# A change to a kernel

A Trainium2 kernel in raw Bass. Each change is traced through the code before it is run; then its result is given, and at the end why.

## The inputs

From the reference program:

~~~python
D_MODEL = 1024
BATCH = 1
SEQ = 256
DEPTH = 2
MIX_WIDTH = D_MODEL
GM_HEADS = 4
GM_WIDTH = MIX_WIDTH // 2
GM_HEAD_DIM = GM_WIDTH // GM_HEADS
GM_CHUNK = 128
GLA_HEADS = 4
GLA_WIDTH = MIX_WIDTH - GM_WIDTH
GLA_DV = GLA_WIDTH // GLA_HEADS
GLA_KEY_WIDTH = GLA_WIDTH // 2
GLA_DK = GLA_KEY_WIDTH // GLA_HEADS
GLA_GATE_RANK = 16
GLA_TAU = 16.0
GLA_CHUNK = 64
IN_COLS = 2 * GM_WIDTH + 2 * GLA_KEY_WIDTH + 2 * GLA_WIDTH + GLA_GATE_RANK
D_FF = 2816
N_EXPERTS = 8
TOP_K = 2
D_FF_EXPERT = 3584
N_DENSE = (DEPTH + 1) // 2
N_MOE = DEPTH // 2
LN_EPS = 1e-5
RMS_EPS = 1e-6
DEEPNORM_ALPHA = (2 * DEPTH) ** 0.25
DEEPNORM_BETA = (8 * DEPTH) ** -0.25
GRID_W = 64
HEAD_DIM = 64
A_HEADS = 8
A_KV_HEADS = 2
B_HEADS = 8
B_KV_HEADS = 2
C_HEADS = D_MODEL // HEAD_DIM
Q_BLOCK = 128
WINDOW = 128
NA_KH = 8
NA_KW = 16
MEM_TOKENS = 256
MEM_HEADS = 4
MEM_HEAD_DIM = D_MODEL // MEM_HEADS
D_FF_2 = 256 * ((8 * D_MODEL // 3 + 255) // 256)
ROPE_THETA = 10000.0
N_ODD = DEPTH // 2
def setup_inputs(seed=0):
    out = dict(first_inputs(seed))
    for name, value in second_inputs(seed + 1).items():
        if name != "x":
            out[name + "_2"] = value
    return out
def setup_inputs(seed=0):
    import zlib
    import numpy as np
    out = dict(_drawn_inputs(seed))
    spreads = {}
    factors = {'gm_ln_b': 8.0,
     'gla_ba': 4.957,
     'ab_q_gain_2': 8.0,
     'ab_k_gain_2': 8.0,
     'ab_sink_2': 8.0,
     'c_rpb_2': 8.0}
    for name, (base, spread) in spreads.items():
        noise = np.random.default_rng([zlib.crc32(name.encode()), seed]).standard_normal(out[name].shape)
        drawn = base * np.exp(spread * noise) if base else spread * noise
        out[name] = __import__('jax').numpy.asarray(drawn.astype(out[name].dtype))
    for name, factor in factors.items():
        out[name] = (out[name] * factor).astype(out[name].dtype)
    return out
~~~

## The kernel

This version passes the check below. Parts that the changes do not touch are left out, as marked.

~~~python
import numpy as np
import concourse.bass as bass
from concourse import mybir
P = 128
F32 = mybir.dt.float32
F32R = mybir.dt.float32r
ALU = mybir.AluOpType
ACT = mybir.ActivationFunctionType
AX = mybir.AxisListType
T = 256
TT = T // P
D = 1024
KT = D // P
DEPTH = 2
LN_EPS, RMS_EPS = 1e-5, 1e-6
ALPHA = (2.0 * DEPTH) ** 0.25
GM_HEADS, GM_DIM = 4, 128
GM_W = GM_HEADS * GM_DIM
GLA_HEADS, GLA_DV, GLA_DK, GLA_RANK, GLA_CHUNK = 4, 128, 64, 16, 64
GLA_W, GLA_KW = GLA_HEADS * GLA_DV, GLA_HEADS * GLA_DK
GLA_TAU = 16.0
NCH = T // GLA_CHUNK
D_FF, D_FFE, N_EXP = 2816, 3584, 8
FC = 256
HD = 64
H2 = HD // 2
GRID_W, NA_KH, NA_KW = 64, 8, 16
ROWS = T // GRID_W
C_HEADS = D // HD
MEM_HEADS = 4
BIAS_ROWS = ROWS + 2
NEG = -1e30
WINDOW = 128
NH = 10
PAIR, FOUR = 64, 32
SLOTS = PAIR + FOUR
FE = 512
NQ = D_FFE // FE
RING = 9
MIX_RING = 6
# ... lines 41 to 46 stand in the diff
PROB = 6
CONST = {}
def build_constants():
    cols = []
    def add(name, a):
        a = np.asarray(a, np.float32).reshape(P, -1)
        start = sum(c.shape[1] for c in cols)
        CONST[name] = (start, a.shape[1])
        cols.append(a)
    eye = np.eye(P, dtype=np.float32)
    add("identity", eye)
    q = np.arange(T).reshape(TT, P).T[:, :, None]
    add("window", np.where(np.abs(q - np.arange(T)) <= WINDOW, 0.0, NEG) * HD ** 0.5)
    w = np.arange(P)[:, None] % GRID_W
    first = np.clip(w - NA_KW // 2, 0, GRID_W - NA_KW)
    k = np.arange(GRID_W)[None]
    add("neighbours", np.where((k >= first) & (k < first + NA_KW), 0.0, NEG)[:, ::-1] * HD ** 0.5)
    t = np.arange(T)
    def angles(pos, dim):
        inv = np.float32(10000.0) ** (-np.arange(0, dim, 2, dtype=np.float32) / np.float32(dim))
        return pos.astype(np.float32)[:, None] * inv[None].astype(np.float32)
    ang_2d = np.concatenate([angles(t // GRID_W, HD // 2), angles(t % GRID_W, HD // 2)], axis=-1)
    for name, ang in (("2d", ang_2d), ("1d", angles(t, HD))):
        for f, both in (("cos", (np.cos(ang), np.cos(ang))), ("sin", (-np.sin(ang), np.sin(ang)))):
            add(f"{f}_{name}", np.concatenate(both, axis=-1).reshape(TT, P, HD).transpose(1, 0, 2))
    add("scan_keep", np.tile((np.arange(2 * T) % GLA_CHUNK != 0).astype(np.float32), (P, 1)))
    add("slot_number", np.tile(np.arange(SLOTS), (P, 1)))
    e = np.arange(N_EXP)
    add("earlier_expert", np.tile((e[None, :] < e[:, None]).astype(np.float32).reshape(1, -1), (P, 1)))
    return np.concatenate(cols, axis=1)
CONST_ARRAY = build_constants()
class Steps:
    def __init__(self, nc, name, counted, by=1):
        self.sem = nc.alloc_semaphore(name)
        self.known = counted.get(name, {})
        self.made = {}
        self.value = 0
        self.by = by
    def step(self, *keys):
        self.value += self.by
        for key in keys:
            assert key not in self.made, key
            self.made[key] = self.value
        return self.sem, self.by
    def same(self, key, made):
        self.made[key] = self.made[made]
    def at(self, *key):
        if self.known:
            return self.sem, self.known[key]
        return self.sem, 1
class Queue:
    def __init__(self, eng):
        self.eng = eng
        self.passed = {}
    def wait_ge(self, sem, value):
        if self.passed.get(sem, 0) < value:
            self.passed[sem] = value
            self.eng.wait_ge(sem, value)
class Program:
    def __init__(self, nc, a, out, counted):
        self.nc, self.a, self.out = nc, a, out
        self.pe, self.act, self.dve = Queue(nc.tensor), Queue(nc.scalar), Queue(nc.vector)
        self.pool, self.sp = Queue(nc.gpsimd), Queue(nc.sync)
        self.all_steps = {}
        self.counted = counted
        self.t = self.steps("tensor_results")
        self.rounded = self.steps("weights_rounded")
        self.s = self.steps("scalar_results")
        self.split = self.steps("weights_split")
        self.v = self.steps("vector_results")
        self.g = self.steps("gpsimd_results")
        self.landed = self.landings("landed")
        self.x_landed = [self.steps(f"x_landed{tt}", 16) for tt in range(TT)]
        self.identity_landed = self.steps("identity_landed", 16)
        self.const_landed = self.steps("consts_landed", 16)
        self.rows_landed = self.steps("param_rows_landed", 16)
        self.small_landed = {st: self.steps(f"small_landed{st}", 16) for st in (0, 2, 3, 6, 9, 10)}
        self.norm_g_landed = self.steps("norm_gain_landed", 16)
        self.gain_landed = self.steps("gains_landed", 16)
        self.stored = self.steps("stores", 16)
        self.place_memory()
        self.plan_slots()
    def steps(self, name, by=1):
        self.all_steps[name] = made = Steps(self.nc, name, self.counted, by)
        return made
    def landings(self, name):
        return [[self.steps(f"slot{i}{part}_{name}", 16) for part in ("", "h")] for i in range(RING)]
    def place_memory(self):
        nc = self.nc
        base = (nc.sbuf_base + 31) // 32 * 32
        at = [base]
        def put(name, shape, dt=F32):
            words = int(np.prod(shape[1:]))
            offset = at[0]
            at[0] += (words * 4 + 31) // 32 * 32
            return nc.alloc_sbuf_tensor_at(name, shape, dt, offset=offset)
        def over(name, shape, dt, offset):
            return nc.alloc_sbuf_tensor_at(name, shape, dt, offset=offset)
        x_at = at[0] = (at[0] + LINE - 1) // LINE * LINE
        self.x_hi = put("x_hi", [P, KT, T], F32R)
        self.x_lo = put("x_lo", [P, KT, T], F32R)
        self.rows = put("x_rows", [P, TT, D])
        gain_at = at[0]
        self.gain = put("gain_bias", [P, 2, D])
        self.consts = put("consts", [P, CONST_ARRAY.shape[1]])
        self.params = put("param_rows", [P, P])
        self.cols = put("param_cols", [P, P])
        self.pickT = put("pickT", [P, TT, P], F32R)
        self.stats = put("stats", [P, TT, 2, 6])
        self.mv = put("mean_var", [P, TT, 2])
        self.rstd = put("rstd", [P, TT])
        self.minus_half = put("minus_half", [P, 32])
        small_at = at[0]
        self.small = put("small", [P, 512])
        self.place = put("slot_of_token", [P, 3, TT, N_EXP])
        self.chosen = put("chosen", [P, TT, N_EXP])
        self.overflow = put("overflow", [P, 1], mybir.dt.int32)
        self.biggest = put("largest_count", [P, 1])
        self.sink = put("sink", [P, 8])
        self.minus_sink = put("minus_sink", [P, 8])
        self.zero = put("zero", [P, 1])
        self.gains = put("gains", [P, 2, HD])
        self.gates = put("gates", [P, TT, N_EXP])
        self.spans = put("chunk_spans", [P, 2, 6])
        self.inv = put("inverse_norms", [P, 32])
        self.vstats = put("gating_stats", [P, TT, GM_HEADS, 8])
        self.att_stats = put("softmax_stats", [P, 16, 3, TT])
        self.raw, self.part_hi, self.part_lo, self.raw_hi = ([[], []] for _ in range(4))
        at[0] = (at[0] + LINE - 1) // LINE * LINE
        for i in range(RING):
            if i == MIX_RING:
                arena = at[0]
# ... lines 179 to 185 stand in the diff
                self.part_hi[turned].append(over(f"{name}part_hi{i}", [P, SLOT], F32R, at_place(hi_at)))
        at[0] = (at[0] + LINE - 1) // LINE * LINE
        silu_at = at[0]
        self.silu = [put(f"silu{i}", [P, FC]) for i in range(2)]
        self.h = [put(f"h{i}", [P, FC]) for i in range(2)]
        self.hT = over("hT", [P, 3, P], F32, at[0])
        self.hT_hi = [put(f"hT_hi{i}", [P, 2, P], F32R) for i in range(2)]
        self.hT_lo = [put(f"hT_lo{i}", [P, 2, P], F32R) for i in range(2)]
        y0_at = at[0]
        at[0] += 9216
        end = at[0]
        assert end <= nc.sbuf_usable_end, (end, nc.sbuf_usable_end)
        self.copied = over("copied_rows", [P, TT, D], F32, x_at)
        self.y = over("y", [SLOTS, D], F32, x_at + 4 * TT * D)
        self.y_hi = over("y_hi", [SLOTS, D], F32R, x_at + 4 * TT * D + 4 * D)
        self.y_lo = over("y_lo", [SLOTS, D], F32R, y0_at)
        self.xe = [over(f"expert_in{i}", [P, KT, SLOTS], F32, gain_at + i * 4 * KT * SLOTS) for i in range(2)]
        self.xe.append(over("expert_in2", [P, KT, SLOTS], F32, y0_at + 4 * D))
        self.gained = over("gained", [P, 2, 2, TT, HD], F32, small_at)
        self.picks = over("picks", [P, 2, TT * SLOTS], F32, small_at)
        self.router_raw = over("router_raw", [P, KT, N_EXP], F32, end - 3072)
        self.router_parts = over("router_parts", [P, KT, 2, N_EXP], F32R, end - 3072 + 4 * KT * N_EXP)
        self.logits = over("router_logits", [P, 512], F32, end - 3072 + 3 * 4 * KT * N_EXP)
        self.before_me = over("tokens_before", [P, 2, P], F32, silu_at)
        def overlay(items):
            o = arena
            made, offset = {}, {}
            for name, shape, dt, same_as in items:
                words = int(np.prod(shape[1:]))
                if same_as is None:
                    offset[name] = o
                    o += (words * 4 + 31) // 32 * 32
                else:
                    offset[name] = offset[same_as]
                made[name] = over(name, shape, dt, offset[name])
            assert o <= end, (o - arena, end - arena)
            return made, offset
        self.gla, _ = overlay([
            ("k_for_chunk", [P, NCH, 2, T], F32, None), ("scoresT", [P, TT, GLA_HEADS, T], F32, None),
            ("u", [P, TT, GM_W], F32, None), ("vg", [P, TT, GM_W], F32, None),
            ("v_gla", [P, TT, GLA_W], F32, None), ("silu_g", [P, TT, GLA_W], F32, None),
            ("q_heads", [P, 2, 2, T], F32, None), ("k_inv", [P, 2, T], F32, None),
            ("log_a", [P, 2, T], F32, None), ("tmp_a", [P, 2, T], F32, None),
            ("b_cum", [P, 2, T], F32, None), ("exp_b", [P, 2, T], F32, None),
            ("ws", [P, GM_HEADS, P], F32, None), ("wsT", [P, GM_HEADS, P], F32, None),
            ("gm_g", [P, GM_W], F32, None), ("gm_b", [P, GM_W], F32, None),
            ("a_raw", [P, KT, GLA_RANK], F32, None),
            ("a_hi", [P, KT, GLA_RANK], F32R, None), ("a_lo", [P, KT, GLA_RANK], F32R, None),
            ("wa2", [GLA_RANK, GLA_KW], F32, None),
            ("cat_hi", [P, KT, T], F32R, "k_for_chunk"), ("cat_lo", [P, KT, T], F32R, "scoresT"),
            ("norm_g", [P, GLA_W], F32, "ws"),
        ])
        self.qkv, at_qkv = overlay([
            ("qT", [P, KT, T], F32, None), ("kT", [P, KT, T], F32, None), ("v_att", [P, TT, D], F32, None),
            ("p0", [P, TT, T], F32, None), ("p1", [P, TT, T], F32, None),
            ("pT0", [P, TT, T], F32, None), ("pT1", [P, TT, T], F32, None),
            ("bias", [P, C_HEADS, BIAS_ROWS, GRID_W], F32, None), ("p2", [P, TT, T], F32, None),
            ("p3", [P, TT, T], F32, None), ("p4", [P, TT, T], F32, None), ("p5", [P, TT, T], F32, None),
            ("cat_hi", [P, KT, T], F32R, "qT"), ("cat_lo", [P, KT, T], F32R, "kT"),
        ])
        self.ab, _ = overlay([
            ("qT", [P, KT, T], F32, None), ("cat_lo", [P, KT, T], F32R, None), ("kT", [P, 4, T], F32, None),
            ("proj", [P, TT, 1536], F32, None),
            ("p0", [P, TT, T], F32, None), ("p1", [P, TT, T], F32, None), ("p2", [P, TT, T], F32, None),
            ("p3", [P, TT, T], F32, None), ("p4", [P, TT, T], F32, None), ("p5", [P, TT, T], F32, None),
            ("pT0", [P, TT, T], F32, None), ("pT1", [P, TT, T], F32, None),
            ("rot0", [P, TT, 12, HD], F32, None), ("rot1", [P, TT, 12, HD], F32, None), ("scratch", [P, 2, NH, HD], F32, None),
            ("cat_hi", [P, KT, T], F32R, "qT"),
        ])
        self.mem_row, self.mem_hi, self.mem_lo = (
            over(name, [P, *shape], dt, at_qkv["bias"] + i * D * TT * 4)
            for i, (name, shape, dt) in enumerate((("mem_row", (TT, D), F32), ("mem_hi", (KT, T), F32R), ("mem_lo", (KT, T), F32R))))
        self.bank = [nc.alloc_psum_tensor(f"bank{i}", [P, 512], F32) for i in range(8)]
    def prob(self, tensors):
        return [tensors[f"p{i}"] for i in range(PROB)]
    def pick(self, e, tt):
        return self.picks[:, (e - 1) % 2, tt * SLOTS:(tt + 1) * SLOTS]
    def const(self, name):
        start, n = CONST[name]
        return self.consts[:, start:start + n]
# ... lines 266 to 310 left out
    def plan_attention(self, st, blocks, turned, wo, last_head):
        n = 2 * len(blocks)
        self.ring.square_blocks(st, [(w, c, kh) for w, c in blocks for kh in range(2)]
                                + [(wo, c, kh) for kh in range(2) for c in (0, 512)], turned)
# ... lines 315 to 323 left out
class Ring:
    def __init__(self, p, landed, rounded, split):
        self.p, self.landed, self.rounded, self.split = p, landed, rounded, split
        self.names, self.load, self.frees = [], {}, []
        self.slot, self.before = {}, {}
        self.turned = {}
    def add(self, name, load, turned=False):
        self.names.append(name)
        self.load[name] = load
        self.turned[name] = int(turned)
    def square_blocks(self, st, blocks, turned=()):
        for n, (w, col, kh) in enumerate(blocks):
            src = w[kh * 512:(kh + 1) * 512, col:col + 512].rearrange("(k p) n -> p k n", p=P)
            self.add((st, n), [("whole", src)], n in turned)
# ... lines 338 to 425 left out
    def where(self, name):
# ... lines 427 to 430 left out
        return self.p.raw[self.turned[name]][i], self.landed[i][0]
# ... lines 432 to 449 left out
    def round(self, *names):
        p = self.p
        for name in self.whole(names):
            i, t = self.slot[name], self.turned[name]
            p.act.wait_ge(*self.landed[i][0].at(name, self.load[name][-1][0]))
            p.nc.scalar.activation(p.part_hi[t][i][:, :], p.raw[t][i][:, :], ACT.Copy).then_inc(*self.rounded.step((name,)))
    def subtract(self, *names):
        p = self.p
        for name in self.whole(names):
            i, t = self.slot[name], self.turned[name]
# ... lines 460 to 472 left out
    def ready(self, name):
        self.p.pe.wait_ge(*self.split.at(name))
        i, t = self.slot[name], self.turned[name]
# ... lines 476 to 958 left out
def pe_gather_two(p, group, part):
    pe, nc = p.pe, p.nc
    first, second = group
# ... lines 962 to 964 left out
    elif first >= 2:
        pe.wait_ge(*p.v.at("added", first - 2, 1, 1))
# ... lines 967 to 972 left out
    mm.then_inc(*p.t.step(("gathered", first, part)))
# ... lines 974 to 1331 left out
def act_mem(p, st):
# ... lines 1333 to 1351 left out
    turned = lambda h: act_turned_p(p, st, pT, h)
# ... lines 1353 to 1356 left out
    turned(0)
    soft(1)
    soft(2)
    turned(1)
# ... lines 1361 to 1363 left out
    turned(2)
# ... lines 1365 to 1367 left out
    turned(3)
# ... lines 1369 to 1387 left out
        nc.scalar.activation(x, x, ACT.Copy, scale=alpha).then_inc(*p.s.step(("total", n)))
# ... lines 1389 to 1734 left out
def dve_ab(p, st):
# ... lines 1736 to 1755 left out
    def rotate(kind, tt):
# ... lines 1757 to 1767 left out
        made.then_inc(*p.v.step(("turned", st, kind, tt)))
        dve.wait_ge(*p.v.at("turned", st, kind, tt))
# ... lines 1770 to 1830 left out
def dve_router(p, st):
# ... lines 1832 to 1837 left out
    first = sm[:, 32:48].rearrange("p (t e) -> p t e", t=TT)
# ... lines 1839 to 1859 left out
    for i in range(2):
        nc.vector.tensor_scalar(first, rank, float(i), None, ALU.is_equal).then_inc(*p.v.step(("is_rank", i)))
        dve.wait_ge(*p.v.at("is_rank", i))
        nc.vector.tensor_tensor(prod, first, logit, ALU.mult).then_inc(*p.v.step(("rank_logit", i)))
# ... lines 1864 to 1886 left out
    nc.vector.tensor_scalar(first, rank, 0.0, None, ALU.is_equal).then_inc(*p.v.step(("is_first",)))
    nc.vector.tensor_scalar(prod, rank, 1.0, None, ALU.is_equal).then_inc(*p.v.step(("is_second",)))
    for tt in range(TT):
        dve.wait_ge(*p.v.at("is_second"))
        nc.vector.tensor_scalar(first[:, tt, :], first[:, tt, :], top[:, tt:tt + 1], None, ALU.mult).then_inc(
            *p.v.step(("first_gate", tt)))
        dve.wait_ge(*p.v.at("first_gate", tt))
        made = nc.vector.scalar_tensor_tensor(out=p.gates[:, tt, :], in0=prod[:, tt, :], scalar=top[:, 2 + tt:3 + tt],
                                              in1=first[:, tt, :], op0=ALU.mult, op1=ALU.add)
    made.then_inc(*p.v.step(("gates",)))
def dve_pick(p, e, first):
# ... lines 1898 to 1900 left out
    for tt in range(TT):
        made = nc.vector.tensor_scalar(p.pick(e, tt), p.const("slot_number"),
                                       p.place[:, (first + e // N_EXP) % 3, tt, e % N_EXP:e % N_EXP + 1], None, ALU.is_equal)
    made.then_inc(*p.v.step(("pick", e)))
def dve_experts(p, st, count, first=0, following=None):
    dve, nc = p.dve, p.nc
    def add(e, halves=range(TT)):
        if e == 0 and first == 0:
# ... lines 1909 to 1937 left out
    for q in range(count * NQ):
# ... lines 1939 to 1960 left out
        for coming in gathered_in(e, count) if c == 2 else ():
            dve_pick(p, coming, first)
# ... lines 1963 to 2122 left out
        kind, which = p.stages[st][:2]
# ... lines 2124 to 2135 left out
        kind, which = p.stages[st][:2]
# ... lines 2137 to 2148 left out
        kind, which = p.stages[st][:2]
# ... lines 2150 to 2161 left out
        kind, which = p.stages[st][:2]
# ... lines 2163 to 2187 left out
def experts_again(p, st):
# ... lines 2189 to 2207 left out
    with nc.If(more > 0):
# ... lines 2209 to 2226 left out
        dve_experts(p, st, 2 * N_EXP, first=1)
# ... lines 2228 to 2247 left out
    before, behind = range(0, moe), range(moe + 1, len(p.stages))
# ... lines 2249 to 2336 left out
~~~

## The check

Each version is built for the chip and then run in the instruction-level simulator with its race detector on. The run must end, and the outputs must be finite and agree with the reference within bounds. A version can fail by a data race, a semaphore race, a deadlock, NaN or inf, wrong values, a read of memory that it has not written, or a refusal by the build. The simulator fills memory that was never written with NaN and refuses most reads of bytes that still belong to an earlier tile.

## Change 1, to the kernel above

~~~diff
--- before.py
+++ after.py
@@ -41,6 +41,7 @@
 SLOT = 2048
 LINE = 128
 APART = 64
+TURNED_AT = 32
 NFF = D_FF // FC
 AHEAD = 4
 PAIRS = [(i, i + 1) for i in range(0, C_HEADS, 2)]
@@ -179,7 +180,7 @@
             raw_at, hi_at = at[0], at[0] + 4 * SLOT + APART
             at[0] = hi_at + 4 * SLOT + APART
             for name, turned in (("", 0), ("turned_", 1)):
-                at_place = lambda first: first + (x_at + turned * APART - first) % LINE
+                at_place = lambda first: first + (x_at + turned * TURNED_AT - first) % LINE
                 self.raw[turned].append(over(f"{name}raw{i}", [P, SLOT], F32, at_place(raw_at)))
                 self.part_lo[turned].append(over(f"{name}part_lo{i}", [P, SLOT], F32R, at_place(raw_at)))
                 self.raw_hi[turned].append(over(f"{name}raw_hi{i}", [P, SLOT], F32, at_place(hi_at)))
~~~

### Trace

1. The diff in order.
   - Hunk 1 adds the constant `TURNED_AT = 32`. It touches no memory itself.
   - Hunk 2 changes `at_place` from `x_at + turned * APART - first` to `x_at + turned * TURNED_AT - first`. This moves the turned aliases of each of the nine ring slots (`turned_raw`, `turned_part_lo`, `turned_raw_hi`, `turned_part_hi`). Untouched are the slot pitch, built from `APART` = 64, and every semaphore, PSUM bank and shape.

2. Which residues are involved? `x_at` is rounded up to `LINE` = 128, and `at[0]` is rounded likewise before the ring loop. Let A be the first slot's address, so A mod 128 = 0. A tensor takes 4 * 2048 = 8192 bytes, or 64 lines.

3. Slot 0 in the old version. `raw_at` = A and `hi_at` = A + 8256, residue 64.
   - Not turned: raw is A to A+8192. Hi adds (0 - 64) % 128 = 64, giving A+8320 to A+16512.
   - Turned: raw adds 64, giving A+64 to A+8256. Hi adds 0, giving A+8256 to A+16448.
   - The next `at[0]` is A + 8256 + 8192 + 64 = A+16512, so both forms fit exactly.

4. Slot 0 in the new version.
   - Turned raw adds 32: A+32 to A+8224, still below `hi_at`.
   - Turned hi adds (32 - 64) % 128 = 96: A+8352 to A+16544.
   - The slot ends at A+16512, so the last 32 bytes, eight fp32 words per partition, lie beyond it.

5. Does the next slot begin there? 16512 = 129 * 128, so slot 1 has residue 0 and its plain `raw1` starts at A+16512 with no shift. The bytes A+16512 to A+16544 are therefore both the tail of `turned_part_hi0` and words 0 to 7 of `raw1`. A turned slot 1 has its raw at A+16544 and just misses them. The pitch keeps the residue, so a middle slot such as 4 repeats this against slot 5. Slot 5 spills into the start of slot 6. If `arena` is taken at i = 6 as the printed `arena = at[0]` says, the spill also hits the first overlay tensor (`k_for_chunk` or `qT`). Slot 8 ends at A + 9 * 16512, already a multiple of 128, so its spill hits `silu0` and `before_me`.

6. Are those tail bytes really used? `round` runs `activation(p.part_hi[t][i][:, :], p.raw[t][i][:, :], ACT.Copy)` over all 2048 words, so a turned block writes its tail. `square_blocks` loads 4 k-groups by 512 columns, which is 2048 words, so the last eight words are real weights and the first eight words of the neighbour are real too.

7. Could every neighbour of a turned block be turned? `self.add((st, n), [("whole", src)], n in turned)` marks individual block numbers with default `()`, so stages mix both forms. The callers' sets are left out, as is the slot allocator. A transition from a turned block to a plain one in the adjacent slot needs only the end of a turned run, and blocks such as `wo` or feed-forward weights follow. Even a turned tenant in slot 5 beside the arena suffices.

8. Does any wait order the pair? `round` waits on `self.landed[i][0]` for its own slot only. Landing semaphores are separate per slot (`slot{i}{part}_{name}`). The purpose of the ring is to load slot i+1 while slot i is being rounded, split or read. The DMA that fills `raw{i+1}` and ScalarE's write of `turned_part_hi{i}` thus have no printed order between them. PE reads of that tail are gated by `ready(name)` on the `split` of that name, which does not mention the neighbour's load. The Trainium skill's DMA page makes the completion semaphore the ordering available, and the neighbour's is not awaited.

9. Could another effect come first? Space: `at[0]` advances as before, so the `end` assertion gives the same result. Alignment: offsets of 32 and 96 suit 4-byte elements under the SBUF start rule. Within one turned slot, raw ends at A+8224 and hi starts at A+8352, so they do not collide. Names agree, since every alias uses the same lambda.

10. Could values go wrong instead? Yes: whichever writer is last corrupts eight columns of a weight block. The race detector would see the unordered overlap while that happens, ahead of the output comparison. Semaphore counts are unchanged, so no hang or semaphore race arises.

11. Weighing: the 32-byte spill is certain by arithmetic, and its collision depends only on a turned block preceding a plain neighbour or the arena. An unordered DMA or engine access to those bytes is the first expected failure, with wrong values second. The forecast is a data race.

Verdict before the run: it fails with a data race (chance of passing: 5 in 100).

### Result

The version failed with a data race.

~~~text
RaceCondition: Single-core race (core 0)
WRITE(turned_part_hi5_122) without proper synchronization with prior op WRITE(k_for_chunk_169) which is Pool instruction #20, but this WRITE is only synchronized with Pool instructions through #6.
Prior Instruction I-3784 :  PL Memset out=[dt.float32@k_for_chunk_169_set:[[2048, 128], [1, 2048]]] mode=Const constant=0  update:S[gpsimd_results]++1
Current Instruction I-2782 : ACT Activation wait:S[slot5_landed]>=16 out=[dt.float32r@turned_part_hi5_122_set:[[2048, 128], [1, 2048]]] in=[dt.float32@turned_raw5_119_set:[[2048, 128], [1, 2048]], 0, 1, 0] func=ActivationFunctionType.Copy  update:S[weights_rounded]++1
~~~

## Trying a fix

Steps 4 and 5 found it: the write of `turned_part_hi5` (I-2782) spills 32 bytes into `k_for_chunk`, first in the arena, which Pool's memset I-3784 writes. The repair must keep residue 32 inside the slot; starting `hi_at` at the turned raw's end does so without a larger pitch.

~~~diff
--- before.py
+++ after.py
@@ -178,6 +178,6 @@
             if i == MIX_RING:
                 arena = at[0]
-            raw_at, hi_at = at[0], at[0] + 4 * SLOT + APART
-            at[0] = hi_at + 4 * SLOT + APART
+            raw_at, hi_at = at[0], at[0] + 4 * SLOT + TURNED_AT
+            at[0] = hi_at + 4 * SLOT + LINE - TURNED_AT
             for name, turned in (("", 0), ("turned_", 1)):
                 at_place = lambda first: first + (x_at + turned * TURNED_AT - first) % LINE
~~~

With A the slot's start, turned raw ends at A+8224, where turned hi now begins, ending at A+16416. Plain hi keeps A+8320 to A+16512, and the pitch stays 16512, so the arena and the space total do not move. Raw and hi stay disjoint across both forms. The remaining risk is a left-out line that relies on the old turned residue of 64. That seems unlikely, so a pass is expected. Chance of passing: 92 in 100.

The patched version passed the check.

The run confirms that the build, race detector and output comparison accept the patched layout; it was not run on a chip. The patch cures the fault: turned hi now ends inside its slot. It adds no wait and gives up nothing, since the turned residue of 32, the 16512-byte pitch and the arena's place all stay. The two edited lines ran only together. The printed code shows no other place to mend.

## Why change 1 failed

The deciding rule is in the message: two overlapping writes need an order, and ScalarE's `round` has none with the memset. Before the change, space protected these lines: the turned hi shift was (64 - 64) % 128 = 0, so the tensor ended at A+16448, inside the slot. The bytes are truly shared, and the Trainium skill's architecture overview calls unsynced concurrent access a real hazard, so a chip can lose weights or zeros; not run.

The trace in hindsight. The forecast was right. Step 4 decided it (A+16544 against A+16512), and step 5 already placed slot 5's spill on `k_for_chunk`. Step 11 is false in "depends only on a turned block preceding a plain neighbour or the arena": slot 8's spill reaches `silu0`, as step 5 says. Step 10's "eight columns of a weight block" is too wide: in a square block the eight words per partition are the last eight columns of the fourth k-group alone on the turned side, and the first eight columns of the first k-group on the side of a plain neighbour. It is also not always a weight block: in the pair that the message names, a `round` that writes last overwrites the first eight words per partition of `k_for_chunk`. Step 3's "both forms fit exactly" is loose: the turned form ends at A+16448, 64 bytes short of A+16512, and only the plain form ends on it. Step 8 argued the neighbour's load from the ring's supposed purpose, and step 7 guessed the mix of turned and plain blocks; both rest on left-out lines. The failing run settles that slot 5 holds a turned block and that its write is unordered with the arena's memset. It leaves the ring-to-ring and `silu0` pairs open. The patched version has none of these spills.

To carry over. When an aliased buffer's alignment shift changes, recompute its end for every start residue against the padding the slot reserves: here a residue of 64 turned a shift of 32 into 96, past the 64 spare bytes.
